# A change to a kernel

A Trainium2 kernel in Tile. Each change is traced through the code before it is run; then its result is given, and at the end why.

## The inputs

From the reference program:

~~~python
D_MODEL = 1024
BATCH = 1
SEQ = 512
DEPTH = 2
N_A = DEPTH // 2
N_B = DEPTH - N_A
MIX_W = D_MODEL
MEM_W = D_MODEL
IN_W = MIX_W + MEM_W
POOL_WINDOWS = (2, 4, 8, 16)
N_POOL = len(POOL_WINDOWS)
POOL_C = MIX_W // N_POOL
DIFF_HEADS = 4
DIFF_HD = 128
DIFF_VD = 2 * DIFF_HD
Q_BLOCK = 128
SUBLN_EPS = 1e-5
ROPE_THETA = 500000.0
ROT_DIM = DIFF_HD // 4
N_MEM = 256
MEM_HEADS = 4
MEM_HD = MEM_W // MEM_HEADS
D_FF = ((8 * D_MODEL // 3 + 255) // 256) * 256
NORM_EPS = 1e-6
kernel_name = "yoco_pool_diffattn_memory_block"
_drawn_inputs = setup_inputs
def setup_inputs(seed: int = 0) -> dict:
    key = jax.random.key(seed)
    ks = jax.random.split(key, 24)
    f32 = jnp.float32
    def nrm(k, shape, fan_in):
        return jax.random.normal(k, shape, f32) * (fan_in ** -0.5)
    def gain(k, shape):
        return 1.0 + 0.02 * jax.random.normal(k, shape, f32)
    return {
        "x": jax.random.normal(ks[0], (BATCH, SEQ, D_MODEL), f32),
        "mem": jax.random.normal(ks[1], (BATCH, N_MEM, D_MODEL), f32),
        "w_in": nrm(ks[2], (DEPTH, D_MODEL, IN_W), D_MODEL),
        "w_out": nrm(ks[3], (DEPTH, IN_W, D_MODEL), IN_W),
        "g_mix": gain(ks[4], (DEPTH, D_MODEL)),
        "g_ffn": gain(ks[5], (DEPTH, D_MODEL)),
        "w_gate": nrm(ks[6], (DEPTH, D_MODEL, D_FF), D_MODEL),
        "w_up": nrm(ks[7], (DEPTH, D_MODEL, D_FF), D_MODEL),
        "w_down": nrm(ks[8], (DEPTH, D_FF, D_MODEL), D_FF),
        "g_mem": gain(ks[9], (DEPTH, D_MODEL)),
        "w_mem_kv": nrm(ks[10], (DEPTH, D_MODEL, 2 * MEM_W), D_MODEL),
        "pool_w": nrm(ks[11], (N_A, N_POOL, POOL_C, POOL_C), POOL_C),
        "pool_scale": 1.0 + 0.1 * jax.random.normal(ks[12], (N_A, MIX_W), f32),
        "g_kv": gain(ks[13], (D_MODEL,)),
        "w_kv": nrm(ks[14], (D_MODEL, DIFF_HEADS * 2 * DIFF_HD + DIFF_HEADS * DIFF_VD), D_MODEL),
        "lam_q1": 0.1 * jax.random.normal(ks[15], (N_B, DIFF_HD), f32),
        "lam_k1": 0.1 * jax.random.normal(ks[16], (N_B, DIFF_HD), f32),
        "lam_q2": 0.1 * jax.random.normal(ks[17], (N_B, DIFF_HD), f32),
        "lam_k2": 0.1 * jax.random.normal(ks[18], (N_B, DIFF_HD), f32),
        "g_subln": gain(ks[19], (N_B, DIFF_VD)),
        "g_final": gain(ks[20], (D_MODEL,)),
    }
def setup_inputs(seed=0):
    import zlib
    import numpy as np
    out = dict(_drawn_inputs(seed))
    spreads = {}
    factors = {'g_mix': 3.506,
     'g_ffn': 2.816,
     'g_mem': 8.0,
     'g_kv': 4.97,
     'g_subln': 8.0,
     'g_final': 2.945}
    for name, (base, spread) in spreads.items():
        noise = np.random.default_rng([zlib.crc32(name.encode()), seed]).standard_normal(out[name].shape)
        drawn = base * np.exp(spread * noise) if base else spread * noise
        out[name] = __import__('jax').numpy.asarray(drawn.astype(out[name].dtype))
    for name, factor in factors.items():
        out[name] = (out[name] * factor).astype(out[name].dtype)
    return out
~~~

## The kernel

This version passes the check below.

~~~python
import math
from contextlib import ExitStack
import concourse.bass as bass
import concourse.tile as tile
from concourse import mybir
from concourse._compat import with_exitstack
F32 = mybir.dt.float32
F32R = mybir.dt.float32r
BF16 = mybir.dt.bfloat16
I32 = mybir.dt.int32
AF = mybir.ActivationFunctionType
ALU = mybir.AluOpType
AX = mybir.AxisListType
P = 128
D = 1024
S = 512
NM = 256
DFF = 2816
KD = D // P
KF = DFF // P
NT = S // P
HEADS = 4
HD = 128
WINDOWS = (2, 4, 8, 16)
NORM_EPS = 1e-6
SUBLN_EPS = 1e-5
LAMBDA_INIT = 0.8 - 0.6 * math.exp(-0.3 * 1)
G_MIX, G_FFN, G_MEM, G_KV, G_FINAL, G_POOL, G_SUB = 0, 16, 32, 48, 56, 64, 72
N_GAIN = 74
N_ACT = 54
N_TMP = 9
N_WR = 3
N_WH = 3
AHEAD = 2
R_SM = 5.0
R_T = 2.2
R_DP = 5.5
R_DS = 3.2
R_N = 2.7
R_X = 1.0
R_ROPE = 7.5
class Pace:
    def __init__(self):
        self.now, self.due = 0.0, {}
    def at(self, event, delay=0.0):
        self.due[event] = self.now + delay
    def when(self, ready):
        return ready if isinstance(ready, float) else self.due.get(ready, math.inf)
    def run(self, tasks):
        tasks = [[t, self.now] for t in tasks]
        while tasks:
            task = next((t for t in tasks if self.when(t[1]) <= self.now), None)
            if task is None:
                self.now = min(self.when(t[1]) for t in tasks)
                assert self.now < math.inf
                continue
            task[1] = self.now
            step = next(task[0], None)
            if step is None:
                tasks.remove(task)
            elif step[0] == "pe":
                self.now += step[1]
                task[1] = self.now
            elif step[0] == "rest":
                task[1] = self.now + step[1]
            elif step[0] == "need":
                task[1] = step[1]
            else:
                tasks.insert(0, [step[1], self.now])
@with_exitstack
def trunk(ctx, tc, xT, memT, w_in, w_out, w_out1, w_gate, w_up, w_down, w_mk, w_mv, pool_w, w_k, w_v,
          gains, lams, c_ident, c_mask, c_rope, c_cnt, out):
    nc = tc.nc
    V, A = nc.vector, nc.scalar
    pace = Pace()
    const = ctx.enter_context(tc.tile_pool(name="const", bufs=1))
    res = ctx.enter_context(tc.tile_pool(name="res", bufs=1))
    act = ctx.enter_context(tc.tile_pool(name="act", bufs=N_ACT))
    big = ctx.enter_context(tc.tile_pool(name="big", bufs=2))
    wr = ctx.enter_context(tc.tile_pool(name="wr", bufs=N_WR))
    wh = ctx.enter_context(tc.tile_pool(name="wh", bufs=N_WH))
    wl = ctx.enter_context(tc.tile_pool(name="wl", bufs=N_WH))
    tmp = ctx.enter_context(tc.tile_pool(name="tmp", bufs=N_TMP))
    sml = ctx.enter_context(tc.tile_pool(name="sml", bufs=8))
    st = ctx.enter_context(tc.tile_pool(name="st", bufs=2))
    ps_mm = ctx.enter_context(tc.tile_pool(name="ps_mm", bufs=4, space=bass.MemoryType.PSUM))
    ps_sc = ctx.enter_context(tc.tile_pool(name="ps_sc", bufs=2, space=bass.MemoryType.PSUM))
    ps_tr = ctx.enter_context(tc.tile_pool(name="ps_tr", bufs=2, space=bass.MemoryType.PSUM))
    def at(name="a"):
        return act.tile([P, S], F32R, tag="a", name=name)
    def bt(name="b"):
        return big.tile([P, 4, S], F32R, tag="b", name=name)
    def tt(name="t"):
        return tmp.tile([P, S], F32, tag="t", name=name)
    def mmps(name="mm"):
        return ps_mm.tile([P, S], F32, tag="mm", name=name)
    def trps(name="tr"):
        return ps_tr.tile([P, S], F32, tag="tr", name=name)
    def small(n, name):
        return sml.tile([P, n], F32, tag=f"s{n}", name=name)
    f = lambda ap: ap.bitcast(F32)
    def mm(ps, l, r, start, stop):
        tc.keep_in_program_order(nc.tensor.matmul(ps, lhsT=l, rhs=r, start=start, stop=stop))
    def tr(out, in_):
        tc.keep_in_program_order(nc.tensor.transpose(out=out, in_=in_, identity=ident))
    def group(ps, terms, first=True, last=True):
        n = len(terms)
        for i, (l, r) in enumerate(terms):
            mm(ps, l, r, first and i == 0, last and i == n - 1)
            if i % 6 == 5 or i == n - 1:
                yield "pe", (i % 6 + 1) * r.shape[-1] / 2370
    def three(whi, wlo, xhi, xlo):
        return [(whi, xhi), (whi, xlo), (wlo, xhi)]
    def split(src, hi, lo, scale=None):
        if scale is None:
            A.copy(out=hi, in_=src)
            V.tensor_tensor(out=lo, in0=src, in1=f(hi), op=ALU.subtract)
        else:
            A.activation(out=hi, in_=src, func=AF.Copy, scale=scale)
            V.scalar_tensor_tensor(out=lo, in0=src, scalar=scale, in1=f(hi), op0=ALU.mult, op1=ALU.subtract)
    plan, loaded, used = [], [], [0]
    def load_w(src, kt, cols, pieces=1):
        raw = wr.tile([P, kt, cols], F32, tag="w", name="raw")
        hi = wh.tile([P, kt, cols], F32R, tag="w", name="whi")
        lo = wl.tile([P, kt, cols], F32R, tag="w", name="wlo")
        n = kt // pieces
        for i in range(pieces):
            s = slice(i * n, (i + 1) * n)
            nc.sync.dma_start(out=raw[:, s, :], in_=src[:, s, :])
            split(raw[:, s, :], hi[:, s, :], lo[:, s, :])
        return hi, lo
    def load_to(n):
        while len(loaded) < min(n, len(plan)):
            loaded.append(load_w(*plan[len(loaded)]))
    def weights():
        used[0] += 1
        load_to(used[0] + AHEAD)
        return loaded[used[0] - 1]
    def unit(loads, go, need=None):
        plan.extend(loads)
        return go, need
    def stream(units):
        for go, need in units:
            if need is not None:
                yield "need", need
            yield from go()
    g_sb = const.tile([P, N_GAIN], F32, name="g_sb")
    nc.scalar.dma_start(out=g_sb, in_=gains)
    def gain(base, k):
        return g_sb[:, base + k:base + k + 1]
    h = [res.tile([P, S], F32, tag=f"h{k}", name=f"h{k}") for k in range(KD)]
    ident = const.tile([P, P], F32, name="ident")
    ident_b = const.tile([P, P], BF16, name="ident_b")
    ones_d = const.tile([P, 2], F32, name="ones_d")
    V.memset(ones_d, 1.0 / D)
    ones_s = const.tile([P, 2], F32, name="ones_s")
    V.memset(ones_s, 1.0 / 256)
    A.copy(out=small(2, "warm"), in_=ones_s)
    class Sums:
        def __init__(self, n=S):
            self.n, self.first, self.acc = n, None, None
        def add(self, t):
            sq = tt("sq")[:, :self.n]
            A.activation(out=sq, in_=t, func=AF.Square)
            if self.first is None:
                self.first = sq
            elif self.acc is None:
                self.acc = tt("acc")[:, :self.n]
                V.tensor_tensor(out=self.acc, in0=self.first, in1=sq, op=ALU.add)
            else:
                V.tensor_tensor(out=self.acc, in0=self.acc, in1=sq, op=ALU.add)
    def columns(acc, n, ones, eps, name, more=None):
        ps = trps("ps_st")
        for i in range(n):
            mm(ps[:, 2 * i:2 * i + 2], acc[:, i * P:(i + 1) * P], ones, True, True)
        v, t = small(n, "var"), small(n, "nt")
        y = sml.tile([P, n], F32, tag=f"r{n}", name=name)
        if more is None:
            V.tensor_scalar_add(v, ps[:, 0:2 * n:2], eps)
        else:
            V.tensor_tensor(out=v, in0=ps[:, 0:2 * n:2], in1=more, op=ALU.add)
        V.tensor_scalar(out=y.bitcast(I32), in0=v.bitcast(I32), scalar1=-0.5, scalar2=float(0x5F3759DF),
                        op0=ALU.mult, op1=ALU.add)
        for _ in range(3):
            V.tensor_tensor(out=t, in0=v, in1=y, op=ALU.mult)
            V.scalar_tensor_tensor(out=t, in0=t, scalar=-0.5, in1=y, op0=ALU.mult, op1=ALU.mult)
            V.scalar_tensor_tensor(out=y, in0=t, scalar=1.5, in1=y, op0=ALU.add, op1=ALU.mult)
        return y
    def rows(cols, n):
        ps = trps("ps_row")
        for i in range(n):
            tr(ps[:, i * P:(i + 1) * P], cols[:, i:i + 1].broadcast_to([P, P]))
        return ps[:, :n * P]
    def norm_rows(sums, n, rest, event, dst, cols=None):
        yield "rest", rest
        y = columns(sums.acc, n, ones_d, NORM_EPS, "rc")
        if cols is not None:
            V.tensor_copy(out=cols, in_=y)
        yield "pe", 0.1
        yield "rest", R_N
        A.copy(out=dst, in_=rows(y, n))
        pace.at(event, 1.0)
        yield "pe", 0.4
    class Norm:
        def __init__(self, base):
            self.base, self.xs, self.sums = base, ([], []), Sums()
        def __call__(self, k):
            x_split(self.base, k, self.xs)
            self.sums.add(h[k])
    def x_split(base, k, xs):
        a, b = at(f"xh{k}"), at(f"xl{k}")
        split(h[k], a, b, gain(base, k))
        xs[0].append(a)
        xs[1].append(b)
    def tile_of(src, kt=KD, pieces=1):
        return [(src[:, ks:min(ks + KD, kt), :], min(KD, kt - ks), P, pieces) for ks in range(0, kt, KD)]
    def proj(ps, xs, kt=KD):
        for ks in range(0, kt, KD):
            n = min(KD, kt - ks)
            whi, wlo = weights()
            terms = []
            for k in range(n):
                terms += three(whi[:, k, :], wlo[:, k, :], xs[0][ks + k], xs[1][ks + k])
            yield from group(ps, terms, ks == 0, ks + n == kt)
    m_row = const.tile([P, NM], F32, name="m_row")
    m_col = const.tile([P, NM // P], F32, name="m_col")
    mem_x, mem_k, mem_v, mem_q = {}, {}, {}, {}
    mo = {0: [], 1: []}
    def mem_load(j):
        t = tt("memraw")
        nc.sync.dma_start(out=t.rearrange("p (k m) -> p k m", k=2), in_=memT[:, 2 * j:2 * j + 2, :])
        return t
    def mem_split(l, j, raw, ms):
        a, b = at("mh"), at("ml")
        for i in range(2):
            sl = slice(i * NM, (i + 1) * NM)
            split(raw[:, sl], a[:, sl], b[:, sl], gain(G_MEM + 8 * l, 2 * j + i))
            ms[0].append(a[:, sl])
            ms[1].append(b[:, sl])
    def mem_keys(l, n, need=None, pieces=1):
        def go():
            kh, kl = at("mkh"), at("mkl")
            pss = []
            for i in range(2):
                ps = mmps("mk")
                yield from proj(ps[:, :NM], mem_x[l])
                pss.append(ps)
            yield "need", "m_row"
            for i, ps in enumerate(pss):
                sl = slice(i * NM, (i + 1) * NM)
                t = tt("mk32")
                V.tensor_tensor(out=t[:, :NM], in0=ps[:, :NM], in1=m_row, op=ALU.mult)
                split(t[:, :NM], kh[:, sl], kl[:, sl])
            mem_k[l, n] = kh, kl
            pace.at(("mk", l, n), 2.5)
        return unit(tile_of(w_mk[l, 2 * n], pieces=pieces) + tile_of(w_mk[l, 2 * n + 1]), go, need)
    def token_major(src, xs, nt, cols, store, event, need=None):
        def go():
            w = [weights() for _ in range(2)]
            x, out = xs(), []
            for t2 in range(nt // 2):
                ps = mmps("v")
                a, b = at("vh"), at("vl")
                for m in range(2):
                    t = 2 * t2 + m
                    tk = slice(t * P, (t + 1) * P)
                    o = slice(m * 256, (m + 1) * 256)
                    terms = []
                    for k in range(KD):
                        whi, wlo = w[k // 4]
                        terms += three(x[0][k][:, tk], x[1][k][:, tk], whi[:, k % 4, :], wlo[:, k % 4, :])
                    yield from group(ps[:, o], terms)
                for m in range(2):
                    t = 2 * t2 + m
                    o = slice(m * 256, (m + 1) * 256)
                    split(ps[:, o], a[:, o], b[:, o], cols[:, t:t + 1])
                out.append((a, b))
            store[event[1:]] = out
            pace.at(event, 2.0)
        return unit([(src[c], 4, 256) for c in range(2)], go, need)
    def mem_values(l, n):
        return token_major(w_mv[l, n], lambda: mem_x[l], 2, m_col, mem_v, ("mv", l, n))
    def mem_queries(l, n, xs, need=None):
        def go():
            mem_q[l, n] = []
            for i in range(2):
                ps = mmps("mq")
                yield from proj(ps, xs())
                a, b = at("mqh"), at("mql")
                split(ps, a, b)
                mem_q[l, n].append((a, b))
            pace.at(("mq", l, n), 2.0)
        return unit(tile_of(w_in[l, KD + 2 * n]) + tile_of(w_in[l, KD + 2 * n + 1]), go, need)
    def mem_chain(l, scales):
        for n in range(HEADS):
            yield "need", ("mk", l, n)
            yield "need", ("mq", l, n)
            pos, neg = scales()
            kh, kl = mem_k[l, n]
            q = mem_q[l, n]
            probs = []
            for pair in range(NT // 2):
                ps = ps_sc.tile([P, 2, NM], F32, tag="sc", name="msc")
                for j in range(2):
                    sl = slice((2 * pair + j) * P, (2 * pair + j + 1) * P)
                    terms = []
                    for i in range(2):
                        kk = slice(i * NM, (i + 1) * NM)
                        terms += three(q[i][0][:, sl], q[i][1][:, sl], kh[:, kk], kl[:, kk])
                    yield from group(ps[:, j, :], terms)
                c = slice(2 * pair, 2 * pair + 2)
                mx, sm = small(2, "mx"), small(2, "sm")
                V.tensor_reduce(out=mx, in_=ps, axis=AX.X, op=ALU.max)
                V.tensor_tensor(out=mx, in0=mx, in1=neg[:, c], op=ALU.mult)
                p = tt("mp").rearrange("p (j m) -> p j m", j=2)
                for j in range(2):
                    A.activation(out=p[:, j, :], in_=ps[:, j, :], func=AF.Exp, bias=mx[:, j:j + 1],
                                 scale=pos[:, 2 * pair + j:2 * pair + j + 1], accum_out=sm[:, j:j + 1])
                V.reciprocal(out=sm, in_=sm)
                for j in range(2):
                    V.tensor_scalar_mul(p[:, j, :], p[:, j, :], sm[:, j:j + 1])
                probs.append(p)
            pace.at(("ms", l, n))
            t = bt("mpt")
            for pair, p in enumerate(probs):
                yield "rest", (R_SM, 1.0)[pair]
                ps = trps("mtr").rearrange("p (m j t) -> p m j t", m=2, j=2)
                for m in range(2):
                    for j in range(2):
                        tr(ps[:, m, j, :], p[:, j, m * P:(m + 1) * P])
                yield "pe", 0.5
                sl = slice(pair * NM, (pair + 1) * NM)
                split(ps.rearrange("p m j t -> p m (j t)"), t[:, 0:2, sl], t[:, 2:4, sl])
            yield "rest", R_T
            yield "need", ("mv", l, n)
            (vh, vl), = mem_v[l, n]
            for i in range(2):
                ps = mmps("mo")
                terms = []
                for m in range(2):
                    sl = slice(m * 256 + i * P, m * 256 + (i + 1) * P)
                    terms += three(vh[:, sl], vl[:, sl], t[:, m, :], t[:, 2 + m, :])
                yield from group(ps, terms)
                a, b = at("moh"), at("mol")
                split(ps, a, b)
                mo[l].append((a, b))
            pace.at(("mo", l, n), 2.0)
    def out_half(src, tiles, need=None, after=None):
        def one(j):
            def go():
                t = tiles()
                ps = mmps("wo")
                yield from proj(ps, ([a for a, _ in t], [b for _, b in t]))
                V.tensor_tensor(out=h[j], in0=ps, in1=h[j], op=ALU.add)
                if after is not None:
                    after(j)
            return unit(tile_of(src[j]), go, need)
        return [one(j) for j in range(KD)]
    def out_quarter(src, tiles, need=None, after=None):
        def two(jj):
            def go():
                t = tiles()
                whi, wlo = weights()
                for i in range(2):
                    j = 2 * jj + i
                    ps = mmps("wo")
                    sl = slice(i * P, (i + 1) * P)
                    terms = []
                    for k in range(4):
                        terms += three(whi[:, k, sl], wlo[:, k, sl], *t[k])
                    yield from group(ps, terms)
                    V.tensor_tensor(out=h[j], in0=ps, in1=h[j], op=ALU.add)
                    if after is not None:
                        after(j)
            return unit([(src[jj], 4, 256)], go, need)
        return [two(jj) for jj in range(KD // 2)]
    def ffn_up(l, norm, rb, hid):
        stock = []
        def one(j):
            def go():
                if j == 0:
                    big_h, big_l = bt("hidh"), bt("hidl")
                    for i in range(4):
                        stock.append((big_h[:, i, :], big_l[:, i, :]))
                pg, pu = mmps("gate"), mmps("up")
                yield from proj(pg, norm.xs)
                if j > 0:
                    t1 = gate(pg)
                yield from proj(pu, norm.xs)
                if j == 0:
                    yield "need", ("rbf", l)
                    t1 = gate(pg)
                t2 = tt("t2")
                V.tensor_tensor(out=t2, in0=pu, in1=rb[l], op=ALU.mult)
                V.tensor_tensor(out=t2, in0=t1, in1=t2, op=ALU.mult)
                a, b = stock[j] if j < 4 else (at("hh"), at("hl"))
                split(t2, a, b)
                hid[0].append(a)
                hid[1].append(b)
            return unit(tile_of(w_gate[l, j]) + tile_of(w_up[l, j]), go)
        def gate(pg):
            t1 = tt("t1")
            V.tensor_tensor(out=t1, in0=pg, in1=rb[l], op=ALU.mult)
            A.activation(out=t1, in_=t1, func=AF.Silu)
            return t1
        return [one(j) for j in range(KF)]
    def ffn_down(l, hid, after, n_tiles=KD):
        def one(j):
            def go():
                ps = mmps("down")
                yield from proj(ps, hid, KF)
                V.tensor_tensor(out=h[j], in0=ps, in1=h[j], op=ALU.add)
                after(j)
            return unit(tile_of(w_down[l, j], KF), go)
        return [one(j) for j in range(n_tiles)]
    mix0 = {}
    zs = {}
    cnt = const.tile([P, 16], F32, name="cnt")
    def pool_in(g):
        w = WINDOWS[g]
        def go():
            pss = []
            if g == order[0]:
                yield "need", "x"
            for i in range(2):
                ps = mmps("z")
                yield from proj(ps, norm0.xs)
                pss.append(ps)
            yield "need", "rb0"
            zs[g] = []
            for ps in pss:
                u = tt("u")
                V.tensor_tensor(out=u, in0=ps, in1=rb0, op=ALU.mult)
                s, d = u, 1
                while d < w:
                    n = tt("win")
                    V.tensor_tensor(out=n[:, d:], in0=s[:, d:], in1=s[:, :S - d], op=ALU.add)
                    A.copy(out=n[:, :d], in_=s[:, :d])
                    s, d = n, 2 * d
                o = tt("pooled")
                V.scalar_tensor_tensor(out=o[:, w:], in0=s[:, w:], scalar=1.0 / w, in1=u[:, w:],
                                       op0=ALU.mult, op1=ALU.subtract)
                V.tensor_tensor(out=o[:, :w], in0=s[:, :w], in1=cnt[:, :w], op=ALU.mult)
                V.tensor_tensor(out=o[:, :w], in0=o[:, :w], in1=u[:, :w], op=ALU.subtract)
                a, b = at("ph"), at("pl")
                split(o, a, b)
                zs[g].append((a, b))
            pace.at(("z", g), 5.0)
        return unit(tile_of(w_in[0, 2 * g]) + tile_of(w_in[0, 2 * g + 1]), go)
    def pool_out(g):
        def go():
            whi, wlo = weights()
            mix0[g] = []
            for e in range(2):
                ps = mmps("py")
                sl = slice(e * P, (e + 1) * P)
                terms = []
                for c in range(2):
                    terms += three(whi[:, c, sl], wlo[:, c, sl], *zs[g][c])
                yield from group(ps, terms)
                a, b = at("mixh"), at("mixl")
                split(ps, a, b, gain(G_POOL, 2 * g + e))
                mix0[g].append((a, b))
        return unit([(pool_w[g], 2, 2 * P)], go, ("z", g))
    diff_q, diff_k, diff_v = {}, {}, {}
    mix1 = []
    rope = const.tile([64, 2, S], F32, name="rope")
    swap = [(i + 16) % 32 for i in range(32)]
    scale = HD ** -0.5
    def roped(srcs, rb=None):
        ts = []
        for ps in srcs:
            t = tt("r32")
            if rb is None:
                A.copy(out=t, in_=ps)
            else:
                V.tensor_tensor(out=t, in0=ps, in1=rb, op=ALU.mult)
            ts.append(t)
        g, r = tt("rg"), tt("rs")
        A.copy(out=g[:32, :], in_=ts[0][:32, :])
        A.copy(out=g[32:64, :], in_=ts[1][32:64, :])
        V.stream_shuffle(out=r[:64, :], in_=g[:64, :], mask=swap)
        V.tensor_tensor(out=r[:64, :], in0=r[:64, :], in1=rope[:, 1, :], op=ALU.mult)
        V.tensor_tensor(out=g[:64, :], in0=g[:64, :], in1=rope[:, 0, :], op=ALU.mult)
        out = []
        for c, t in enumerate(ts):
            sl = slice(32 * c, 32 * c + 32)
            V.tensor_tensor(out=t[sl, :], in0=g[sl, :], in1=r[sl, :], op=ALU.add)
            a, b = at("rh"), at("rl")
            split(t, a, b)
            out.append((a, b))
        return out
    def diff_qk(src, n, xs, store, event, rb=None, need=None):
        def go():
            pss = []
            for c in range(2):
                ps = mmps("qk")
                yield from proj(ps, xs())
                pss.append(ps)
            store[n] = roped(pss, rb)
            pace.at((event, n), R_ROPE)
        return unit(tile_of(src[2 * n]) + tile_of(src[2 * n + 1]), go, need)
    def diff_values(n):
        return token_major(w_v[n], lambda: xk, NT, rc1, diff_v, ("dv", n))
    def diff_scores(n, probs, s0):
        yield "need", ("dk", n)
        yield "need", ("dq", n)
        for i in range(NT):
            w_ = (i + 1) * P
            w = max(w_, 256)
            qs = slice(i * P, (i + 1) * P)
            mx, s1 = small(2, "dmx"), small(1, "s1")
            pr = []
            for c in range(2):
                ps = ps_sc.tile([P, S], F32, tag="sc", name="dsc")
                (qh, ql), (kh, kl) = diff_q[n][c], diff_k[n][c]
                for z, (l_, r_) in enumerate(three(qh[:, qs], ql[:, qs], kh[:, :w], kl[:, :w])):
                    mm(ps[:, :w], l_, r_, z == 0, False)
                mm(ps[:, i * P:w_], ident_b, mask_b, False, True)
                yield "pe", 3 * w / 2370 + 0.06
                V.tensor_reduce(out=mx[:, c:c + 1], in_=ps[:, :w_], axis=AX.X, op=ALU.max)
                V.tensor_tensor(out=mx[:, c:c + 1], in0=mx[:, c:c + 1], in1=neg1[:, 1, i:i + 1], op=ALU.mult)
                p = tt("dp")
                A.activation(out=p[:, :w_], in_=ps[:, :w_], func=AF.Exp, bias=mx[:, c:c + 1],
                             scale=pos1[:, 1, i:i + 1], accum_out=s0[:, i:i + 1] if c == 0 else s1)
                pr.append(p)
            V.reciprocal(out=s1, in_=s1)
            V.scalar_tensor_tensor(out=s1, in0=s1, scalar=neg_lam, in1=s0[:, i:i + 1], op0=ALU.mult, op1=ALU.mult)
            V.scalar_tensor_tensor(out=pr[0][:, :w_], in0=pr[1][:, :w_], scalar=s1, in1=pr[0][:, :w_],
                                   op0=ALU.mult, op1=ALU.add)
            probs.append(pr[0])
            pace.at(("dp", n, i), R_DP)
            if i == 0:
                pace.at(("ds", n))
            yield "rest", R_DS
    def diff_chain():
        for n in range(HEADS):
            s0, probs = small(NT, "s0"), []
            yield "spawn", diff_scores(n, probs, s0)
            yield "need", ("ds", n)
            ah, al = bt("ath"), bt("atl")
            V.memset(f(ah[:, 3, 256:384]), 0.0)
            V.memset(f(al[:, 3, 256:384]), 0.0)
            for i in range(NT):
                yield "need", ("dp", n, i)
                ps = trps("dtr").rearrange("p (j t) -> p j t", j=NT)
                for j in range(i + 1):
                    tr(ps[:, j, :], probs[i][:, j * P:(j + 1) * P])
                yield "pe", 0.11 * (i + 1)
                sl = slice(i * P, (i + 1) * P)
                split(ps[:, :i + 1, :], ah[:, :i + 1, sl], al[:, :i + 1, sl])
            yield "rest", R_T
            yield "need", ("dv", n)
            v = diff_v[n,]
            o32, sq = [], []
            for e in range(2):
                ps = mmps("do")
                for j in range(NT):
                    lo_ = min(j * P, 256)
                    vh, vl = v[j // 2]
                    col = slice((j % 2) * 256 + e * P, (j % 2) * 256 + (e + 1) * P)
                    yield from group(ps[:, lo_:], three(vh[:, col], vl[:, col], ah[:, j, lo_:], al[:, j, lo_:]),
                                     j == 0, j == NT - 1)
                o = tt("o32")
                A.copy(out=o, in_=ps)
                s = tt("osq")
                A.activation(out=s, in_=o, func=AF.Square)
                o32.append(o)
                sq.append(s)
            V.tensor_tensor(out=sq[0], in0=sq[0], in1=sq[1], op=ALU.add)
            yield "spawn", sub_norm(n, o32, sq[0], s0)
    def sub_norm(n, o32, acc, s0):
        yield "rest", 3.0
        e0 = small(NT, "e0")
        V.scalar_tensor_tensor(out=e0, in0=s0, scalar=SUBLN_EPS, in1=s0, op0=ALU.mult, op1=ALU.mult)
        y = columns(acc, NT, ones_s, None, "rco", more=e0)
        yield "pe", 0.1
        yield "rest", R_N
        ro = rows(y, NT)
        yield "pe", 0.4
        for e in range(2):
            V.scalar_tensor_tensor(out=o32[e], in0=o32[e], scalar=g_sub[:, e:e + 1], in1=ro, op0=ALU.mult, op1=ALU.mult)
            a, b = at("dh"), at("dl")
            split(o32[e], a, b)
            mix1.append((a, b))
        pace.at(("mix", n), 3.0)
    norm0, norm1, xk = Norm(G_MIX), Norm(G_MIX + 8), ([], [])
    norm_f = [Norm(G_FFN), Norm(G_FFN + 8)]
    rbf = {}
    hids = [([], []), ([], [])]
    half = [Sums(NM) for _ in range(2)]
    rb0 = st.tile([P, S], F32, tag="rb", name="rb0")
    x0, x1 = lambda: norm0.xs, lambda: norm1.xs
    order = (3, 2, 1, 0)
    first = [mem_keys(0, 0, pieces=2), mem_keys(0, 1), mem_values(0, 0), pool_in(3)]
    for i in range(1, 4):
        first += [pool_in(order[i]), pool_out(order[i - 1])]
    first += [mem_queries(0, 0, x0), pool_out(order[3]), mem_values(0, 1)]
    for n in range(1, HEADS):
        if n > 1:
            first += [mem_keys(0, n, ("ms", 0, n - 1))]
        first += [mem_queries(0, n, x0, ("ms", 0, n - 1))]
        if n > 1:
            first += [mem_values(0, n)]
    first += out_half(w_out[0], lambda: [t for g in range(4) for t in mix0[g]])
    first += out_half(w_out[1], lambda: mo[0], ("mo", 0, 3), norm_f[0])
    feed0 = ffn_up(0, norm_f[0], rbf, hids[0]) + ffn_down(0, hids[0], norm1)
    rc1 = const.tile([P, NT], F32, name="rc1")
    rb1 = st.tile([P, S], F32, tag="rb", name="rb1")
    def resplit():
        yield "need", ("dq", 3)
        for k in range(KD):
            x_split(G_KV, k, xk)
            yield "rest", R_X
        pace.at("xk")
    second = [mem_queries(1, 0, x1), mem_keys(1, 0), mem_values(1, 0), diff_qk(w_in[1], 0, x1, diff_q, "dq")]
    for n in (1, 2):
        second += [mem_keys(1, n, ("ms", 1, n - 1)), mem_queries(1, n, x1), mem_values(1, n),
                   diff_qk(w_in[1], n, x1, diff_q, "dq")]
    second += [mem_queries(1, 3, x1, ("ms", 1, 2)), diff_qk(w_in[1], 3, x1, diff_q, "dq"),
               mem_keys(1, 3), mem_values(1, 3),
               diff_qk(w_k, 0, lambda: xk, diff_k, "dk", rb1, "xk"), diff_values(0)]
    second += out_half(w_out[2], lambda: mo[1], ("mo", 1, 3))
    for n in range(1, HEADS):
        second += [diff_qk(w_k, n, lambda: xk, diff_k, "dk", rb1, ("ds", n - 1)), diff_values(n)]
    second += out_quarter(w_out1[0], lambda: mix1[:4], ("mix", 1))
    second += out_quarter(w_out1[1], lambda: mix1[4:], ("mix", 3), norm_f[1])
    def after(j):
        for i in range(2):
            half[i].add(h[j][:, i * NM:(i + 1) * NM])
    def finish(i, y):
        sl = slice(i * NM, (i + 1) * NM)
        rf = rows(y, NM // P)
        for kk in range(KD // 2):
            o = tt("out").rearrange("p (k m) -> p k m", k=2)
            for c in range(2):
                k = 2 * kk + c
                V.scalar_tensor_tensor(out=o[:, c, :], in0=h[k][:, sl], scalar=gain(G_FINAL, k), in1=rf,
                                       op0=ALU.mult, op1=ALU.mult)
            nc.sync.dma_start(out=out[:, 2 * kk:2 * kk + 2, sl], in_=o)
    def final(i):
        yield "rest", 2.5
        y = columns(half[i].acc, NM // P, ones_d, NORM_EPS, "rf")
        yield "pe", 0.1
        yield "rest", R_N
        finish(i, y)
    def last_tile():
        w = [weights() for _ in range(3)]
        terms = []
        for k in range(KF):
            whi, wlo = w[k // KD]
            terms += three(whi[:, k % KD, :], wlo[:, k % KD, :], hids[1][0][k], hids[1][1][k])
        for i in range(2):
            sl = slice(i * NM, (i + 1) * NM)
            ps = mmps("down")
            yield from group(ps[:, :NM], [(l_, r_[:, sl]) for l_, r_ in terms])
            V.tensor_tensor(out=h[KD - 1][:, sl], in0=ps[:, :NM], in1=h[KD - 1][:, sl], op=ALU.add)
            half[i].add(h[KD - 1][:, sl])
            yield "spawn", final(i)
    feed1 = ffn_up(1, norm_f[1], rbf, hids[1]) + ffn_down(1, hids[1], after, KD - 1)
    feed1 += [unit(tile_of(w_down[1, KD - 1], KF), last_tile)]
    raw, ms0 = [], ([], [])
    for j in range(KD // 2):
        raw.append(mem_load(j))
        mem_split(0, j, raw[j], ms0)
        if j == 0:
            load_to(1)
    mem_x[0] = ms0
    load_to(2)
    nc.sync.dma_start(out=ident, in_=c_ident)
    m_sums = Sums(NM)
    for k in range(KD):
        m_sums.add(raw[k // 2][:, (k % 2) * NM:(k % 2 + 1) * NM])
    def x_in():
        for k in range(KD):
            if k in (0, 4):
                load_to(3 + k // 4)
            nc.sync.dma_start(out=h[k], in_=xT[:, k, :])
        yield "need", "m_row"
        load_to(5)
        for k in range(KD):
            x_split(G_MIX, k, norm0.xs)
        pace.at("x")
        load_to(6)
        for k in range(KD):
            norm0.sums.add(h[k])
        pace.at("xx")
        yield "spawn", norm_rows(norm0.sums, NT, 7.0, "rb0", rb0, rc0)
    nc.sync.dma_start(out=cnt, in_=c_cnt)
    lam_in = tt("lam_in").rearrange("p (a b) -> p a b", a=4)
    nc.sync.dma_start(out=lam_in, in_=lams.broadcast_to([P, 4, HD]))
    nc.sync.dma_start(out=rope, in_=c_rope)
    mask32 = tt("mask32")
    nc.sync.dma_start(out=mask32[:, :P], in_=c_mask)
    mask_b = const.tile([P, P], BF16, name="mask_b")
    rc0 = const.tile([P, NT], F32, name="rc0")
    pos0, neg0 = const.tile([P, NT], F32, name="pos0"), const.tile([P, NT], F32, name="neg0")
    def scales0():
        V.tensor_scalar_mul(pos0, rc0, 1.0 / 16)
        V.tensor_scalar_mul(neg0, rc0, -1.0 / 16)
        return pos0, neg0
    V.tensor_copy(out=ident_b, in_=ident)
    V.tensor_copy(out=mask_b, in_=mask32[:, :P])
    lp = tt("lp")[:, :2 * HD].rearrange("p (a b) -> p a b", a=2)
    V.tensor_tensor(out=lp, in0=lam_in[:, 0:4:2, :], in1=lam_in[:, 1:4:2, :], op=ALU.mult)
    ls = const.tile([P, 2], F32, name="ls")
    V.tensor_reduce(out=ls, in_=lp, axis=AX.X, op=ALU.add)
    A.activation(out=ls, in_=ls, func=AF.Exp)
    neg_lam = const.tile([P, 1], F32, name="neg_lam")
    V.scalar_tensor_tensor(out=neg_lam, in0=ls[:, 1:2], scalar=-LAMBDA_INIT, in1=ls[:, 0:1], op0=ALU.add, op1=ALU.subtract)
    g_sub = const.tile([P, 2], F32, name="g_sub")
    V.tensor_scalar_mul(g_sub, g_sb[:, G_SUB:G_SUB + 2], 1.0 - LAMBDA_INIT)
    pace.run([norm_rows(m_sums, NM // P, 7.0, "m_row", m_row, m_col), x_in(),
              mem_chain(0, scales0), stream(first)])
    rbf[0] = st.tile([P, S], F32, tag="rb", name="rbf0")
    pace.run([norm_rows(norm_f[0].sums, NT, 4.0, ("rbf", 0), rbf[0]), stream(feed0)])
    mem_x[1] = [], []
    for j in range(KD // 2):
        mem_split(1, j, mem_load(j), mem_x[1])
    pos1 = const.tile([P, 2, NT], F32, name="pos1")
    neg1 = const.tile([P, 2, NT], F32, name="neg1")
    made = []
    def scales1():
        if not made:
            for i, s in enumerate((1.0 / 16, scale)):
                V.tensor_scalar_mul(pos1[:, i, :], rc1, s)
                V.tensor_scalar_mul(neg1[:, i, :], rc1, -s)
            made.append(1)
        return pos1[:, 0, :], neg1[:, 0, :]
    pace.run([norm_rows(norm1.sums, NT, 4.0, "rb1", rb1, rc1), mem_chain(1, scales1), diff_chain(), resplit(), stream(second)])
    rbf[1] = st.tile([P, S], F32, tag="rb", name="rbf1")
    pace.run([norm_rows(norm_f[1].sums, NT, 4.0, ("rbf", 1), rbf[1]), stream(feed1)])
def _constants():
    import numpy as np
    ident = np.eye(P, dtype=np.float32)
    mask = np.where(np.arange(P)[None, :] <= np.arange(P)[:, None], 0.0, -1e30).astype(np.float32)
    rot = HD // 4
    inv = np.power(np.float32(500000.0), -np.arange(0, rot, 2, dtype=np.float32) / np.float32(rot)).astype(np.float32)
    ang = (np.arange(S, dtype=np.float32)[:, None] * inv[None, :]).astype(np.float32)
    c, s = np.cos(ang).T, np.sin(ang).T
    rope = np.stack([np.concatenate([c, c] * 2), np.concatenate([-s, s] * 2)], axis=1).astype(np.float32)
    cnt = np.broadcast_to((1.0 / np.arange(1, 17)).astype(np.float32), (P, 16))
    return {"c_ident": ident, "c_mask": mask, "c_rope": rope, "c_cnt": cnt}
def _laid_out(i):
    import numpy as np
    a = {k: np.asarray(v) for k, v in i.items()}
    def feature(x):
        return x.T.reshape(-1, P, x.shape[0]).transpose(1, 0, 2)
    def blocks(w, cols=P):
        *lead, k, n = w.shape
        w = w.reshape(*lead, k // P, P, n // cols, cols)
        m = len(lead)
        return w.transpose(*range(m), m + 2, m + 1, m, m + 3)
    def wide(w, kt, cols):
        *lead, k, n = w.shape
        m = len(lead)
        w = w.reshape(*lead, k // (kt * P), kt, P, n // cols, cols)
        return w.transpose(*range(m), m + 3, m, m + 2, m + 1, m + 4)
    def moved(w):
        w = w.reshape(w.shape[0], HEADS, 2, 4, HD // 4)
        return np.concatenate([w[:, :, :1], w[:, :, 1:, [1, 0, 2, 3]]], axis=2).reshape(w.shape[0], -1)
    w_in = np.stack([a["w_in"][0], np.concatenate([moved(a["w_in"][1][:, :D]), a["w_in"][1][:, D:]], axis=1)])
    w_out = a["w_out"].reshape(2, 2, D, D)
    g = np.concatenate(
        [a[n].reshape(-1, P).T for n in ("g_mix", "g_ffn", "g_mem", "g_kv", "g_final", "pool_scale", "g_subln")], axis=1
    )
    return {
        "xT": feature(a["x"][0]),
        "memT": feature(a["mem"][0]),
        "w_in": blocks(w_in),
        "w_out": blocks(np.stack([w_out[0, 0], w_out[0, 1], w_out[1, 1]])),
        "w_out1": wide(w_out[1, 0], 4, 2 * P).swapaxes(0, 1),
        "w_gate": blocks(a["w_gate"]),
        "w_up": blocks(a["w_up"]),
        "w_down": blocks(a["w_down"]),
        "w_mk": blocks(a["w_mem_kv"][:, :, :D]),
        "w_mv": wide(a["w_mem_kv"][:, :, D:], 4, 2 * P),
        "pool_w": a["pool_w"][0].reshape(4, 2, P, 2 * P).transpose(0, 2, 1, 3),
        "w_k": blocks(moved(a["w_kv"][:, :D])),
        "w_v": wide(a["w_kv"][:, D:], 4, 2 * P),
        "gains": g,
        "lams": np.stack([a[n][0] for n in ("lam_q1", "lam_k1", "lam_q2", "lam_k2")])[None],
    }
def kernel(**inputs):
    import numpy as _np
    import concourse.bacc as _bacc
    from concourse.bass_utils import run_bass_kernel_spmd as _run
    nc = _bacc.Bacc("TRN2", target_bir_lowering=False, num_devices=1)
    arrays, args = {}, []
    for name, v in {**_laid_out(inputs), **_constants()}.items():
        v = _np.ascontiguousarray(v)
        arrays[f"in_{name}"] = v
        args.append(nc.dram_tensor(f"in_{name}", v.shape, mybir.dt.from_np(v.dtype), kind="ExternalInput").ap())
    out = nc.dram_tensor("out_0", (P, KD, S), F32, kind="ExternalOutput").ap()
    with tile.TileContext(nc) as tc:
        trunk(tc, *args, out)
    r = _run(nc, [arrays], core_ids=[0])
    got = _np.asarray(r.results[0]["out_0"])
    return _np.ascontiguousarray(got.transpose(2, 1, 0).reshape(1, S, D))
~~~

## The check

Each version is built for the chip and then run in the instruction-level simulator with its race detector on. The run must end, and the outputs must be finite and agree with the reference within bounds. A version can fail by a data race, a semaphore race, a deadlock, NaN or inf, wrong values, a read of memory that it has not written, or a refusal by the build. The simulator fills memory that was never written with NaN and refuses most reads of bytes that still belong to an earlier tile. Tile gives a tile its slot at its first write; tiles of one tag take their slots in the order in which the code first writes them, while other ready work may be reordered; a deadlock over slots is found when the kernel is built.

## Change 1, to the kernel above

~~~diff
--- before.py
+++ after.py
@@ -39,6 +39,11 @@
 R_N = 2.7
 R_X = 1.0
 R_ROPE = 7.5
+R_M = 9.0
+R_F = 1.6
+R_Q = 4.0
+R_K = 1.2
+R_0 = 3.0
 class Pace:
     def __init__(self):
         self.now, self.due = 0.0, {}
@@ -197,7 +202,7 @@
         if cols is not None:
             V.tensor_copy(out=cols, in_=y)
         yield "pe", 0.1
-        yield "rest", R_N
+        yield "rest", 4.0
         A.copy(out=dst, in_=rows(y, n))
         pace.at(event, 1.0)
         yield "pe", 0.4
@@ -242,9 +247,11 @@
             kh, kl = at("mkh"), at("mkl")
             pss = []
             for i in range(2):
-                ps = mmps("mk")
+                ps = mmps("mk") if l or n else ps_sc.tile([P, S], F32, tag="sc", name="mk")
                 yield from proj(ps[:, :NM], mem_x[l])
                 pss.append(ps)
+            yield "spawn", leave(pss, kh, kl)
+        def leave(pss, kh, kl):
             yield "need", "m_row"
             for i, ps in enumerate(pss):
                 sl = slice(i * NM, (i + 1) * NM)
@@ -254,7 +261,7 @@
             mem_k[l, n] = kh, kl
             pace.at(("mk", l, n), 2.5)
         return unit(tile_of(w_mk[l, 2 * n], pieces=pieces) + tile_of(w_mk[l, 2 * n + 1]), go, need)
-    def token_major(src, xs, nt, cols, store, event, need=None):
+    def token_major(src, xs, nt, cols, store, event, after):
         def go():
             w = [weights() for _ in range(2)]
             x, out = xs(), []
@@ -270,16 +277,21 @@
                         whi, wlo = w[k // 4]
                         terms += three(x[0][k][:, tk], x[1][k][:, tk], whi[:, k % 4, :], wlo[:, k % 4, :])
                     yield from group(ps[:, o], terms)
-                for m in range(2):
-                    t = 2 * t2 + m
-                    o = slice(m * 256, (m + 1) * 256)
-                    split(ps[:, o], a[:, o], b[:, o], cols[:, t:t + 1])
                 out.append((a, b))
-            store[event[1:]] = out
-            pace.at(event, 2.0)
-        return unit([(src[c], 4, 256) for c in range(2)], go, need)
+                yield "spawn", leave(ps, t2, out)
+        def leave(ps, t2, out):
+            yield "need", after
+            a, b = out[t2]
+            for m in range(2):
+                t = 2 * t2 + m
+                o = slice(m * 256, (m + 1) * 256)
+                split(ps[:, o], a[:, o], b[:, o], cols[:, t:t + 1])
+            if t2 == nt // 2 - 1:
+                store[event[1:]] = out
+                pace.at(event, 2.0)
+        return unit([(src[c], 4, 256) for c in range(2)], go)
     def mem_values(l, n):
-        return token_major(w_mv[l, n], lambda: mem_x[l], 2, m_col, mem_v, ("mv", l, n))
+        return token_major(w_mv[l, n], lambda: mem_x[l], 2, m_col, mem_v, ("mv", l, n), "m_row")
     def mem_queries(l, n, xs, need=None):
         def go():
             mem_q[l, n] = []
@@ -384,25 +396,25 @@
                         stock.append((big_h[:, i, :], big_l[:, i, :]))
                 pg, pu = mmps("gate"), mmps("up")
                 yield from proj(pg, norm.xs)
-                if j > 0:
-                    t1 = gate(pg)
+                t1 = tt("t1")
+                yield "spawn", gate(pg, t1, ("gate", l, j))
                 yield from proj(pu, norm.xs)
-                if j == 0:
-                    yield "need", ("rbf", l)
-                    t1 = gate(pg)
+                a, b = stock[j] if j < 4 else (at("hh"), at("hl"))
+                hid[0].append(a)
+                hid[1].append(b)
+                yield "spawn", leave(pu, t1, a, b)
+            def leave(pu, t1, a, b):
+                yield "need", ("gate", l, j)
                 t2 = tt("t2")
                 V.tensor_tensor(out=t2, in0=pu, in1=rb[l], op=ALU.mult)
                 V.tensor_tensor(out=t2, in0=t1, in1=t2, op=ALU.mult)
-                a, b = stock[j] if j < 4 else (at("hh"), at("hl"))
                 split(t2, a, b)
-                hid[0].append(a)
-                hid[1].append(b)
             return unit(tile_of(w_gate[l, j]) + tile_of(w_up[l, j]), go)
-        def gate(pg):
-            t1 = tt("t1")
+        def gate(pg, t1, event):
+            yield "need", ("rbf", l)
             V.tensor_tensor(out=t1, in0=pg, in1=rb[l], op=ALU.mult)
             A.activation(out=t1, in_=t1, func=AF.Silu)
-            return t1
+            pace.at(event)
         return [one(j) for j in range(KF)]
     def ffn_down(l, hid, after, n_tiles=KD):
         def one(j):
@@ -426,6 +438,8 @@
                 ps = mmps("z")
                 yield from proj(ps, norm0.xs)
                 pss.append(ps)
+            yield "spawn", leave(pss)
+        def leave(pss):
             yield "need", "rb0"
             zs[g] = []
             for ps in pss:
@@ -501,7 +515,7 @@
             pace.at((event, n), R_ROPE)
         return unit(tile_of(src[2 * n]) + tile_of(src[2 * n + 1]), go, need)
     def diff_values(n):
-        return token_major(w_v[n], lambda: xk, NT, rc1, diff_v, ("dv", n))
+        return token_major(w_v[n], lambda: xk, NT, rc1, diff_v, ("dv", n), "rb1")
     def diff_scores(n, probs, s0):
         yield "need", ("dk", n)
         yield "need", ("dq", n)
@@ -596,12 +610,9 @@
     for i in range(1, 4):
         first += [pool_in(order[i]), pool_out(order[i - 1])]
     first += [mem_queries(0, 0, x0), pool_out(order[3]), mem_values(0, 1)]
-    for n in range(1, HEADS):
-        if n > 1:
-            first += [mem_keys(0, n, ("ms", 0, n - 1))]
-        first += [mem_queries(0, n, x0, ("ms", 0, n - 1))]
-        if n > 1:
-            first += [mem_values(0, n)]
+    first += [mem_queries(0, 1, x0, ("ms", 0, 0)), mem_keys(0, 2),
+              mem_queries(0, 2, x0, ("ms", 0, 1)), mem_values(0, 2), mem_keys(0, 3),
+              mem_queries(0, 3, x0, ("ms", 0, 2)), mem_values(0, 3)]
     first += out_half(w_out[0], lambda: [t for g in range(4) for t in mix0[g]])
     first += out_half(w_out[1], lambda: mo[0], ("mo", 0, 3), norm_f[0])
     feed0 = ffn_up(0, norm_f[0], rbf, hids[0]) + ffn_down(0, hids[0], norm1)
@@ -631,15 +642,12 @@
     def finish(i, y):
         sl = slice(i * NM, (i + 1) * NM)
         rf = rows(y, NM // P)
-        for kk in range(KD // 2):
-            o = tt("out").rearrange("p (k m) -> p k m", k=2)
-            for c in range(2):
-                k = 2 * kk + c
-                V.scalar_tensor_tensor(out=o[:, c, :], in0=h[k][:, sl], scalar=gain(G_FINAL, k), in1=rf,
-                                       op0=ALU.mult, op1=ALU.mult)
-            nc.sync.dma_start(out=out[:, 2 * kk:2 * kk + 2, sl], in_=o)
+        for k in range(KD):
+            o = tt("out")[:, :NM]
+            V.scalar_tensor_tensor(out=o, in0=h[k][:, sl], scalar=gain(G_FINAL, k), in1=rf, op0=ALU.mult, op1=ALU.mult)
+            nc.sync.dma_start(out=out[:, k, sl], in_=o)
     def final(i):
-        yield "rest", 2.5
+        yield "rest", R_F
         y = columns(half[i].acc, NM // P, ones_d, NORM_EPS, "rf")
         yield "pe", 0.1
         yield "rest", R_N
@@ -669,49 +677,48 @@
     load_to(2)
     nc.sync.dma_start(out=ident, in_=c_ident)
     m_sums = Sums(NM)
-    for k in range(KD):
-        m_sums.add(raw[k // 2][:, (k % 2) * NM:(k % 2 + 1) * NM])
+    mask_b = const.tile([P, P], BF16, name="mask_b")
+    neg_lam = const.tile([P, 1], F32, name="neg_lam")
+    g_sub = const.tile([P, 2], F32, name="g_sub")
     def x_in():
         for k in range(KD):
             if k in (0, 4):
                 load_to(3 + k // 4)
             nc.sync.dma_start(out=h[k], in_=xT[:, k, :])
-        yield "need", "m_row"
-        load_to(5)
-        for k in range(KD):
             x_split(G_MIX, k, norm0.xs)
         pace.at("x")
         load_to(6)
+        nc.sync.dma_start(out=cnt, in_=c_cnt)
+        for k in range(KD):
+            m_sums.add(raw[k // 2][:, (k % 2) * NM:(k % 2 + 1) * NM])
+        yield "spawn", norm_rows(m_sums, NM // P, R_M, "m_row", m_row, m_col)
+        yield "rest", R_Q
         for k in range(KD):
             norm0.sums.add(h[k])
-        pace.at("xx")
-        yield "spawn", norm_rows(norm0.sums, NT, 7.0, "rb0", rb0, rc0)
-    nc.sync.dma_start(out=cnt, in_=c_cnt)
-    lam_in = tt("lam_in").rearrange("p (a b) -> p a b", a=4)
-    nc.sync.dma_start(out=lam_in, in_=lams.broadcast_to([P, 4, HD]))
-    nc.sync.dma_start(out=rope, in_=c_rope)
-    mask32 = tt("mask32")
-    nc.sync.dma_start(out=mask32[:, :P], in_=c_mask)
-    mask_b = const.tile([P, P], BF16, name="mask_b")
+            yield "rest", R_K
+        yield "spawn", norm_rows(norm0.sums, NT, R_0, "rb0", rb0, rc0)
+        yield "rest", 20.0
+        lam_in = tt("lam_in").rearrange("p (a b) -> p a b", a=4)
+        nc.sync.dma_start(out=lam_in, in_=lams.broadcast_to([P, 4, HD]))
+        nc.sync.dma_start(out=rope, in_=c_rope)
+        mask32 = tt("mask32")
+        nc.sync.dma_start(out=mask32[:, :P], in_=c_mask)
+        V.tensor_copy(out=ident_b, in_=ident)
+        V.tensor_copy(out=mask_b, in_=mask32[:, :P])
+        lp = tt("lp")[:, :2 * HD].rearrange("p (a b) -> p a b", a=2)
+        V.tensor_tensor(out=lp, in0=lam_in[:, 0:4:2, :], in1=lam_in[:, 1:4:2, :], op=ALU.mult)
+        ls = const.tile([P, 2], F32, name="ls")
+        V.tensor_reduce(out=ls, in_=lp, axis=AX.X, op=ALU.add)
+        A.activation(out=ls, in_=ls, func=AF.Exp)
+        V.scalar_tensor_tensor(out=neg_lam, in0=ls[:, 1:2], scalar=-LAMBDA_INIT, in1=ls[:, 0:1], op0=ALU.add, op1=ALU.subtract)
+        V.tensor_scalar_mul(g_sub, g_sb[:, G_SUB:G_SUB + 2], 1.0 - LAMBDA_INIT)
     rc0 = const.tile([P, NT], F32, name="rc0")
     pos0, neg0 = const.tile([P, NT], F32, name="pos0"), const.tile([P, NT], F32, name="neg0")
     def scales0():
         V.tensor_scalar_mul(pos0, rc0, 1.0 / 16)
         V.tensor_scalar_mul(neg0, rc0, -1.0 / 16)
         return pos0, neg0
-    V.tensor_copy(out=ident_b, in_=ident)
-    V.tensor_copy(out=mask_b, in_=mask32[:, :P])
-    lp = tt("lp")[:, :2 * HD].rearrange("p (a b) -> p a b", a=2)
-    V.tensor_tensor(out=lp, in0=lam_in[:, 0:4:2, :], in1=lam_in[:, 1:4:2, :], op=ALU.mult)
-    ls = const.tile([P, 2], F32, name="ls")
-    V.tensor_reduce(out=ls, in_=lp, axis=AX.X, op=ALU.add)
-    A.activation(out=ls, in_=ls, func=AF.Exp)
-    neg_lam = const.tile([P, 1], F32, name="neg_lam")
-    V.scalar_tensor_tensor(out=neg_lam, in0=ls[:, 1:2], scalar=-LAMBDA_INIT, in1=ls[:, 0:1], op0=ALU.add, op1=ALU.subtract)
-    g_sub = const.tile([P, 2], F32, name="g_sub")
-    V.tensor_scalar_mul(g_sub, g_sb[:, G_SUB:G_SUB + 2], 1.0 - LAMBDA_INIT)
-    pace.run([norm_rows(m_sums, NM // P, 7.0, "m_row", m_row, m_col), x_in(),
-              mem_chain(0, scales0), stream(first)])
+    pace.run([x_in(), mem_chain(0, scales0), stream(first)])
     rbf[0] = st.tile([P, S], F32, tag="rb", name="rbf0")
     pace.run([norm_rows(norm_f[0].sums, NT, 4.0, ("rbf", 0), rbf[0]), stream(feed0)])
     mem_x[1] = [], []
~~~

### Trace

1. Hunks in order.
 - Five constants are added; only R_M, R_F, R_Q, R_K and R_0 are read.
 - `norm_rows` rests 4.0 before the row transposes (tag "tr").
 - `mem_keys`: head (0,0) accumulates in `ps_sc` tag "sc"; the exit moves to a spawned `leave`.
 - `token_major`: `leave` waits for `after`, "m_row" or "rb1".
 - `ffn_up`: `gate` and `leave` are spawned; `hid` is filled before the writes.
 - `pool_in`: the exit is spawned.
 - `first`: `mem_keys(0, 2)` and `(0, 3)` lose their needs.
 - `finish`: one [128, 256] tile and DMA per k.
 - `x_in`: absorbs `m_sums`, both norms, the lambda and mask setup, and `load_to(6)` at time 0.

2. Pace clock for the first run. `x_in` has no yield that waits until `yield "spawn", norm_rows(m_sums...)`, so at time 0 it has emitted the x loads and splits, weight loads 3 to 6, and the mem squares. `norm_rows` rests 9.0. A 24-term group costs 24*256/2370 = 2.6 at width 256 and 5.2 at width 512. mem_keys(0,0) ends at 5.2, mem_keys(0,1) near 10.4 and mem_values(0,0) near 15.7. The m columns are emitted just after 9 and the rows near 13.5 to 14; "m_row" falls due about 15.

3. Does a deferred exit leave too many PSUM tiles open? "sc" has 2 buffers, both held by mem_keys(0,0), and no score tile is written before ("mk",0,0). "mm" has 4: mem_keys(0,1) takes 2, mem_values(0,0) 1, pool_in(3) 2. The fifth must wait for a release that depends on m_row. The row transposes precede pool_in(3) in PE order, since 14 < 15.7, so the matmul waiting for a slot is behind the transposes that free it. No cycle. A mem_keys(0,1) tile is also released without needing pool_in.

4. pool_in(3) against rb0. Squares of x go out from 4.0 in steps of about 1.2 and end near 14 to 15. R_0 = 3.0 puts the columns near 18 and the rows near 22 to 23, inside pool_in(3), which ends near 27. Its two tiles are read by `leave` before pool_in(2) needs more than four. `need ("z", g)` on pool_out still waits for the event that `leave` sets, so `zs[g]` exists by then.

5. Weight slots: does `load_to(6)` with `used[0]` = 0 deadlock three slots? Plan entries: mem_keys(0,0) 1 and 2, mem_keys(0,1) 3 and 4, mem_values(0,0) 5 and 6. The hi/lo write of 4 waits for the matmuls of 1, that of 5 for 2, that of 6 for 3. Those matmuls read `ms0` and weights 1 to 3, all emitted before the splits that wait, and write free "sc" and "mm" slots. Even in strict ScalarE order the chain moves on. mem_values(0,0) then loads 7 and 8; load 8 waits for weight 5, whose matmuls need no m_row. Raw slots free on their own splits. Closed.

6. Tag "t", 9 slots. The four `raw` tiles stay live until `m_sums`; no other "t" tile is written before, as `x_split` uses none. Squares then roll: first, second, acc, with earlier ones released after each add. `m_sums.acc` lives to its columns near 9, beside acc and first of x: small. `lam_in`, `mask32` and `lp` come at about 35, each released by reads emitted in the same stretch. Each pool `leave` emits u, windows and pooled with no yield between. No wait on a later writer.

7. Tag "a", 54 slots. Fixed after the pool: mem_x 8, norm0 16, mix 16 = 40. After mem_values(0,1): k1 2, v0 2, v1 2 = 46, as head 0 scores have gone out and free q0 and k0. At mem_keys(0,2): mo0 4, k1 2, v1 2, q1 4 give 52, and k2 makes 54. Head 1 scores go out around there and free q1 and k1, six slots; q2 and mo1 bring the count back to 54. Head 2 scores fall in mem_values(0,2) and free q2 and k2, leaving 48; v2 and k3 make 52.

8. The tightest point is mem_queries(0,3): 40 + mo 12 + k3 2 = 54, and q3's first pair wants two more. Does that block its own release? `norm0.xs` is last read by the second projection of that same unit, which writes another "mm" tile and reads only weights and x. It runs without the first pair's split, and sixteen slots return. Closed.

9. FFN. Columns come at about 5.2; with the 4.0 rest the rows come near 10.5 and ("rbf", l) near 11.5, after `pu` of j = 0. Gate 0 and leave 0 are emitted after the first chunk of j = 1, with pg0, pu0 and pg1 open: three of four banks. Row transposes precede that chunk. From j = 1 each gate runs at its spawn and each `leave` before the stream resumes, as `tasks.insert(0, ...)` puts it first. All 22 hidden tiles are written in code before `ffn_down` reads them. The "a" sum is 16 + 36 = 52.

10. `token_major` with two `t2` trips: if both leaves were blocked, the later would run first and store `out`; the event is delayed 2.0 and the other runs at the same time value. For diff values "rb1" is long past, and `rc1` is written ahead of that event. The m case has one trip. Both halves of one bank finish accumulating before either is read; the Trainium skill's PSUM page says a `first_mm` clears written-bits, not data, so the first half survives the second group's start.

11. Names and first reads. `mask_b`, `neg_lam`, `g_sub` are created before `x_in` runs, written near 35, and read in the third run; `pace.run` returns only when its tasks are empty. `ident` is loaded before any transpose. `cnt` is loaded before the pool leaves. `rc0` exists before `pace.run` and is written about 18; `scales0` reads it near 80. `rope` loads in the first run. Each closure's `leave` is defined before its `go` executes.

12. `finish`: o is [128, 256], `out[:, k, sl]` is [128, 256], `rf` is [128, 256], with k from 0 to 7. Only one input is PSUM. Slots roll behind the DMAs, with `half[1].acc` one further live tile.

13. The riskiest new access is the deferred read of the mem_keys and mem_values PSUM tiles behind m_row; it is closed by the rows being emitted before pool_in(3) wants the fifth "mm" tile. Next is q3 at 54 of 54 "a" slots, closed by the independent second projection. The arithmetic is unchanged throughout. The forecast is a pass, with slot deadlock as the remaining doubt.

Verdict before the run: it passes the check (chance of passing: 86 in 100).

### Result

The version passed the check.

## Why change 1 passed

A near version read memory that it had not written, or went out of bounds:

~~~text
RuntimeError: Attempt to read data for sbuf tensor cnt_114 (id: 22) accessed memory that's uninitialized
~~~

From that version to this one (the hunks that bear on the fault; 6 others are left out):

~~~diff
--- before.py
+++ after.py
@@ -691,4 +689,5 @@
         pace.at("x")
         load_to(6)
+        nc.sync.dma_start(out=cnt, in_=c_cnt)
         for k in range(KD):
             m_sums.add(raw[k // 2][:, (k % 2) * NM:(k % 2 + 1) * NM])
@@ -700,5 +699,4 @@
         yield "spawn", norm_rows(norm0.sums, NT, R_0, "rb0", rb0, rc0)
         yield "rest", 20.0
-        nc.sync.dma_start(out=cnt, in_=c_cnt)
         lam_in = tt("lam_in").rearrange("p (a b) -> p a b", a=4)
         nc.sync.dma_start(out=lam_in, in_=lams.broadcast_to([P, 4, HD]))
~~~

The constants for the first `w` columns are the fragile point: `leave` in `pool_in` reads `cnt[:, :w]`. Tile can only order a read after writes traced before it, so the DMA into `cnt` must be emitted first in `Pace` order.

Here `nc.sync.dma_start(out=cnt, in_=c_cnt)` stands after `load_to(6)` in `x_in`. `x_in` is the first task and yields nothing before that line, so the load is traced at time 0. The first pool exit comes after two mem_keys, one mem_values and pool_in(3): 3 * 5.2 + 10.4, about 26.

The near version had the DMA after `yield "rest", 20.0`. Its rest constants are not printed; with those of this version the squares end near 4.0 + 8 * 1.2 = 13.6, which puts the DMA near 34. The pool(3) exit, near 26 by the same count, then reads `cnt` with no earlier write. The message names `cnt_114` as uninitialized, which fits exactly; that it was pool(3)'s read is likely, as the message gives no instruction.

The rests of this version alone would not mend this: by the count above the resume lies near 34. The deciding rule comes from the code's trace order together with the message. The other names written late, `rope`, `ident_b`, `mask_b`, `neg_lam` and `g_sub`, are read only from the third `pace.run`, so the late block is harmless for them.

On a chip. No chip run of this version is shown, and a pass in the simulator leaves that open.

The trace in hindsight. The forecast was right. Step 11 decided it, with "`cnt` is loaded before the pool leaves", but it gave neither the line nor the times: time 0 against about 26. Step 13 ranked the PSUM exits behind `m_row` as riskiest, while the near run shows `cnt` as the place that broke. The pass settles the doubts over slots: the fifth "mm" tile in step 3, the six early weight loads in step 5 and q3 at 54 of 54 in step 8 gave no deadlock in the build. No step rested on left-out lines.

To carry over. When constant loads move into a paced generator beside deferred readers, compute for each loaded name the time its DMA is emitted and the time of its first reader, and require the DMA to be emitted first.
